# A change to a kernel

A Trainium2 kernel in raw Bass. Each change is traced through the code before it is run; then its result is given, and at the end why.

## The inputs

From the reference program:

~~~python
D_MODEL = 1024
BATCH = 1
SEQ = 256
DEPTH = 1
CHUNK = 64
SSM_INNER = 1024
SSM_HEAD_DIM = 64
SSM_HEADS = SSM_INNER // SSM_HEAD_DIM
SSM_GROUPS = 2
SSM_STATE = 128
SSM_CONV = 4
SSM_CONV_DIM = SSM_INNER + 2 * SSM_GROUPS * SSM_STATE
LRU_WIDTH = 1024
LRU_BLOCKS = 16
LRU_BLOCK = LRU_WIDTH // LRU_BLOCKS
LRU_CONV = 4
LRU_C = 8.0
FFN_DIM = 3072
FFN_CONV = 3
N_BRANCHES = 2
RMS_EPS = 1e-6
IN_SPLITS = (
    SSM_INNER,
    SSM_INNER + SSM_CONV_DIM,
    SSM_INNER + SSM_CONV_DIM + SSM_HEADS,
    SSM_INNER + SSM_CONV_DIM + SSM_HEADS + LRU_WIDTH,
    SSM_INNER + SSM_CONV_DIM + SSM_HEADS + 2 * LRU_WIDTH,
)
N_IN = SSM_INNER + SSM_CONV_DIM + SSM_HEADS + 2 * LRU_WIDTH + N_BRANCHES * D_MODEL
N_BRANCH = 4
BRANCH_W = D_MODEL // 2
DN_HEADS = 4
DN_DK = BRANCH_W // DN_HEADS
DN_DV = BRANCH_W // DN_HEADS
DN_CHUNK = 64
CONV_W = 4
GM_GROUPS = 4
GM_CH = BRANCH_W // GM_GROUPS
GM_CHUNK = 128
SW_HEADS = 8
SW_KV_HEADS = 2
SW_HD = BRANCH_W // SW_HEADS
def setup_inputs(seed=0):
    out = dict(first_inputs(seed))
    for name, value in second_inputs(seed + 1).items():
        if name != "x":
            out[name + "_2"] = value
    return out
def setup_inputs(seed=0):
    import zlib
    import numpy as np
    out = dict(_drawn_inputs(seed))
    spreads = {}
    factors = {'lru_br': 27.634,
     'lru_bi': 8.0,
     'gate_b': 7.344,
     'ffn_conv_b': 2.719,
     'norm_mem_2': 8.0,
     'gm_norm_2': 15.675,
     'sinks_2': 42.408,
     'a_log_2': 4.158,
     'dt_bias_2': 3.186,
     'dn_norm_2': 8.0,
     'spatial_b_2': 8.0}
    for name, (base, spread) in spreads.items():
        noise = np.random.default_rng([zlib.crc32(name.encode()), seed]).standard_normal(out[name].shape)
        drawn = base * np.exp(spread * noise) if base else spread * noise
        out[name] = __import__('jax').numpy.asarray(drawn.astype(out[name].dtype))
    for name, factor in factors.items():
        out[name] = (out[name] * factor).astype(out[name].dtype)
    return out
~~~

## The kernel

This version passes the check below. Parts that the changes do not touch are left out, as marked.

~~~python
from contextlib import ExitStack
import numpy as np
import concourse.bass as bass
from concourse import mybir
F = mybir.dt.float32
R = mybir.dt.float32r
BF = mybir.dt.bfloat16
I32 = mybir.dt.int32
ALU = mybir.AluOpType
ACT = mybir.ActivationFunctionType
AX = mybir.AxisListType
MUL, ADD, SUB, MAX, MIN = ALU.mult, ALU.add, ALU.subtract, ALU.max, ALU.min
P = 128
T = 256
D = 1024
EPS = 1e-6
# ... lines 17 to 121 left out
        self.sem, self.n, self.at = sem, 0, {}
    def now(self, *event):
        self.n += 1
        self.at[event] = self.n
        return self.sem, 1
    def of(self, *event):
        return self.sem, self.at.get(event, 1) if Tally.counting else self.at[event]
    def also(self, *event):
        self.at[event] = self.n
# ... lines 131 to 136 left out
    def activation(self, *a, **k):
        return self
# ... lines 139 to 174 left out
    def until(self, t):
        while self.t < t:
            yield
# ... lines 178 to 189 left out
    bank, n = {}, 0
# ... lines 191 to 221 left out
    before, had = {}, {}
    for name, b in bank.items():
        before[name] = had.get(b)
        had[b] = name
    return bank, before
BANK, BEFORE = bank_table()
# ... lines 228 to 233 left out
T_SW = [(179, 181, 190)] + [(191 + 4 * n, 193 + 4 * n, 194 + 4 * n) for n in range(7)]
SPLIT_AT = {3: 1, 1: 0, 2: 1, 0: 0}
SW_ORDER = [(i, a) for i in range(4) for a in range(2)]
# ... lines 237 to 243 stand in the diff
    DN_SEQ += [(f"inv{_l}{_h}", "D") for _h in range(2)]
for _l in (32, 64):
    DN_SEQ += [(f"qt{_l}{_h}", "A") for _h in range(2)] + [(f"cq{_l}{_h}", "A") for _h in range(2)]
    DN_SEQ += [(f"inv{_l}{_h}", "D") for _h in range(2)]
# ... lines 248 to 254 stand in the diff
def build_program(nc, ws, par, con, masks, bd, rows, swt, xin, xtok, min_, post, decay, gates2, out):
    ctx = ExitStack()
    with ctx:
# ... lines 258 to 265 left out
        PB = [ctx.enter_context(nc.psum_tensor(f"bank{i}", [P, 512], F)) for i in range(8)]
# ... lines 267 to 274 left out
        def pc(name, i=0, n=1):
            return parT[:, POFF[name] + i:POFF[name] + i + n]
# ... lines 277 to 281 left out
        def ar(kb, *shape):
            n = 1
            for k in shape:
                n *= k
            v = ARENA[:, kb * 256:kb * 256 + n]
            if len(shape) == 2:
                return v.rearrange("p (a b) -> p a b", a=shape[0])
            if len(shape) == 3:
                return v.rearrange("p (a b c) -> p a b c", a=shape[0], b=shape[1])
            return v
# ... lines 292 to 296 left out
        SM = sb("sm", [P, 394])
        NW = SM[:, 304:352].rearrange("p (a b) -> p a b", a=3)
# ... lines 299 to 309 left out
        RAWX = (ar(21, 2, T), ar(23, 2, T))
# ... lines 311 to 327 left out
        POSTW = {"mixpost": ar(76, 1024), "fpost": ar(64, 1024), "post2": ar(70, 1024)}
        MK = ar(40, 4, T)
        MV = ar(48, 2, 512)
        FC = ar(52, 2 * 2, T)
        FF = ar(56, 2, T)
        QKV = ar(0, 12, T)
        SWQt, SWK_ = ar(12, 4, T), ar(16, 1, T)
        SWVt, SWV_ = ar(17, 1, T), ar(18, 2, 128)
        XQ = ar(19, 4, T)
        UV = ar(23, 8, T)
# ... lines 338 to 345 stand in the diff
        M2 = (ar(40, 2, 512), ar(48, 2, 512))
        GTH = (ar(27, 2, 512), ar(31, 2, 512))
        BRB = [[BR[:, w, 1024 * q:1024 * q + 1024].rearrange("p (k t) -> p k t", k=4) for w in range(2)] for q in range(2)]
        YF = {3: XQ, 2: SWQt, 1: UV[:, 0:4, :], 0: QKV[:, 0:4, :]}
        VQ = PX[:, :].rearrange("p (k t) -> p k t", k=4)
        lam = SM[:, 0:40].rearrange("p (a b) -> p a b", a=5)
        sp2 = SM[:, 40:48]
        hbr, hbi, hgb = SM[:, 48:56], SM[:, 56:64], SM[:, 64:80]
        aneg, nsp4, an2 = SM[:, 80:81], SM[:, 88:96], SM[:, 81:82]
        cols_dt = SM[:, 96:160].rearrange("p (a b) -> p a b", a=4)
        dtr, adt, acs = (DTR[0:16, i, :] for i in range(3))
# ... lines 357 to 362 stand in the diff
            return PB[bank][:, T * j:T * j + T]
        def two(bank):
            return PB[bank][:, :].rearrange("p (k t) -> p k t", k=2)
        def heads(bank):
            return PB[bank][:, :].rearrange("p (h e) -> p h e", h=4)
# ... lines 368 to 378 left out
        a_sq, d_add, p_norm, d_rs = tally("norm_square"), tally("norm_add"), tally("norm_sum"), tally("norm_rsqrt")
        d_f, a_hh, d_hl, g_hl = tally("normed"), tally("h_hi"), tally("h_lo"), tally("h_lo2")
        a_ev, d_ev = tally("evac_act"), tally("evac_dve")
        a_cv, d_cv, a_silu = tally("conv_first"), tally("conv_taps"), tally("conv_silu")
# ... lines 383 to 393 left out
        p_rw, a_rw, d_rw, g_rw = tally("rows_pe"), tally("rows_act"), tally("rows_dve"), tally("rows_pool")
        p_dn, a_dn, d_dn = tally("dn_pe"), tally("dn_act"), tally("dn_dve")
# ... lines 396 to 420 left out
        def row_stats(kind, tt):
            s = SM[:, 364 + 14 * kind + 7 * tt:371 + 14 * kind + 7 * tt]
            return [s[:, 0:2]] + [s[:, i:i + 1] for i in range(2, 7)]
# ... lines 424 to 431 stand in the diff
                c, u = UNITS[q]
                e.dma_start(RAW[q % NR][:, :], ws[c, :, 1024 * u:1024 * u + 1024]).then_inc(s_raw[q % NR], 16)
            fetch(0)
# ... lines 435 to 442 left out
            for q in range(NR, NU):
# ... lines 444 to 460 left out
                if q == LAST["gmu2"]:
                    e.wait_ge(*d_rw.of("beta"))
                    e.wait_ge(*a_rw.of("eg"))
                    e.dma_start(gates2[0], ROW[0:4, 0, :]).then_inc(s_gates[0], 16)
                    e.dma_start(gates2[1:3].rearrange("i h t -> h i t"), ROW[4:8, 1:3, :]).then_inc(s_gates[0], 16)
# ... lines 466 to 468 left out
                if q == LAST["dnq0"] + NS + NR:
                    e.wait_ge(*a_ev.of("free", "mv", 1))
                    e.dma_start(swtT, swt).then_inc(s_sp, 16)
# ... lines 472 to 478 stand in the diff
            for tt in range(2):
                for c in range(2):
                    e.wait_ge(*d_ns.of("x", "post2", tt, c))
                    e.dma_start(out[:, tt, halves(c)], XT[:, tt, halves(c)]).then_inc(s_out, 16)
            e.wait_ge(s_out, 64)
        def pe_program(e):
# ... lines 485 to 489 left out
            def mm(o, l, r, st=True, sp=True):
                return e.matmul(o, l, r, start=st, stop=sp, skip_group_check=True)
# ... lines 492 to 529 left out
            def turned(name, u, k0, xh, xl, first, last, tokens=(0, 1)):
                wh, wl = weights(u, 2)
                for tt in tokens:
                    if first:
                        bank_free((pair(name), tt))
                    o, sl = PB[BANK[pair(name), tt]][:, :], slice(128 * tt, 128 * tt + 128)
# ... lines 536 to 568 left out
            def turn_rows(tag, tt):
                def turn():
                    e.wait_ge(*a_ns.of("scaled", tag, tt, 0))
                    e.wait_ge(*d_ns.of("scaled", tag, tt, 1))
                    if tt == 0:
                        for b in (0, 3):
                            bank_free(("turn", tag, b))
                    for k in range(8):
                        m = tr(PB[TURN_BANK[tag][k // 2]][:, T * (k % 2) + 128 * tt:T * (k % 2) + 128 * tt + 128],
                               XS[:, tt, 128 * k:128 * k + 128])
                    m.then_inc(*p_ht.now(tag, tt))
                return turn
            def column_sums(bank, col, tiles, first, last):
                for k, t in enumerate(tiles):
                    for hf in range(2):
                        m = mm(PB[bank][:, col + hf:col + hf + 1], t[:, 128 * hf:128 * hf + 128], ones[:, 0:1],
                               first and k == 0 and hf == 0, last and k == len(tiles) - 1)
                return m
            def spread(bank, at, c, first):
                for hf in range(2):
                    m = mm(PB[bank][:, at + 128 * hf:at + 128 * hf + 128], NW[:, 0, c + hf:c + hf + 1].to_broadcast([P, P]),
                           ident, first and hf == 0)
                return m
# ... lines 592 to 652 left out
            def lru_lane():
                for k in range(8):
# ... lines 655 to 662 left out
                    mm(PB[7][:, T:512], bdT[:, 8 + k, :], XC[:, k, :]).then_inc(*p_lru.now(k))
# ... lines 664 to 670 left out
                m.then_inc(*p_rw.now("cols"))
                yield
            def dn_lane():
                q_, k_, v_ = QKV[:, 0:4, :], QKV[:, 4:8, :], QKV[:, 8:12, :]
                def bank(name):
                    n = DN_AT[name]
                    if n >= 3 and DN_SEQ[n - 3][0] not in ("kt1", "vt0", "vt1"):
                        e.wait_ge(*dn_emptied(DN_SEQ[n - 3][0]))
                    return PB[dn_bank(name)]
                def prods(name, hf, l, r):
                    ps = bank(name)
                    for h in range(4):
                        m = mm(ps[:, 128 * h:128 * h + 128], l[:, hf, h, :], r[:, hf, h, :])
                    m.then_inc(*p_dn.now(name))
                def turn(name, tiles):
                    ps = bank(name)
# ... lines 687 to 713 stand in the diff
                    yield from walk.until(170 + 2 * h)
                    if h == 0:
                        e.wait_ge(*d_dn.of("vt1"))
# ... lines 717 to 725 stand in the diff
                    e.wait_ge(*d_dn.of("strict", hf))
                    ps = PB[dn_bank(f"tl{hf}")]
                    for h in range(4):
                        m = tr(ps[:, 128 * h:128 * h + 128], DLT[:, hf, h, :])
                    m.then_inc(*p_dn.now(f"tl{hf}"))
                Q = WK[4]
                for level, d, dT, d2, d2T in dn_levels():
                    for hf in range(2):
# ... lines 734 to 739 left out
                        else:
                            e.wait_ge(*a_dn.of(f"sq{level - 1}{hf}t"))
# ... lines 742 to 770 left out
                U, W_ = WK[0], WK[1]
# ... lines 772 to 777 left out
                S = WK[2][:, 0, :, :]
                for c in range(4):
                    hf, r = c // 2, slice(64 * (c % 2), 64 * (c % 2) + 64)
                    if c > 0:
                        yield from walk.until(197 + 2 * c)
                        e.wait_ge(*d_dn.of("s", c))
                        ps = bank(f"vn{c}")
                        for h in range(4):
                            m = mm(ps[r, 128 * h:128 * h + 128], W_[:, hf, h, r], S[:, h, :])
                        m.then_inc(*p_dn.now(f"vn{c}"))
                    yield from walk.until(198 + 2 * c)
                    e.wait_ge(*(d_dn.of(f"vn{c}") if c else a_dn.of("w1")))
                    if c < 3:
                        ps = bank(f"kv{c}")
                        for h in range(4):
                            m = mm(ps[:, 128 * h:128 * h + 128], KT[r, hf, h, :], U[r, hf, h, :])
                        m.then_inc(*p_dn.now(f"kv{c}"))
# ... lines 795 to 820 stand in the diff
                e.wait_ge(*a_gm.of("sq"))
                e.wait_ge(*d_ev.of("dn_ba"))
                column_sums(7, 0, [VQ[:, g, :] for g in range(4)], True, True).then_inc(*p_gm.now("sum"))
                yield from walk.until(170)
                e.wait_ge(*d_rs.of("gm"))
                for hf in range(2):
                    m = mm(PB[7][:, 128 * hf:128 * hf + 128], NW2[:, 0, hf:hf + 1].to_broadcast([P, P]), ident, hf == 0)
                m.then_inc(*p_gm.now("row"))
                for n in range(2):
                    yield from walk.until(171 + n)
                    e.wait_ge(*(a_gm.of("vt", 0) if n else d_gm.of("v", 3)))
                    for g in range(4):
                        m = tr(PB[7][:, 128 * g:128 * g + 128], UV[:, 4 + g, 128 * n:128 * n + 128])
                    m.then_inc(*p_gm.now("vt", n))
                for gp in range(2):
                    yield from walk.until(173 + gp)
                    if gp == 0:
                        e.wait_ge(*d_gm.of("ws"))
                        e.wait_ge(*a_gm.of("vt", 1))
# ... lines 840 to 875 left out
            def sw_lane():
# ... lines 877 to 882 left out
                m.then_inc(*p_sw.now("vt"))
                for n, (i, a_) in enumerate(SW_ORDER):
                    r = slice(64 * a_, 64 * a_ + 64)
                    kt, q = SWK_[r, 0, :], SWQt[r, i, :]
                    yield from walk.until(T_SW[n][0])
                    if n == 0:
                        e.wait_ge(*d_sw.of("vt"))
# ... lines 890 to 893 left out
                    mm(PB[6][:, 128:384], q[:, 128:256], kt, False, True).then_inc(*p_sw.now("s", i, a_))
# ... lines 895 to 902 left out
                    mm(o[:, 0:T], SWV_[:, 0, r], pt[:, 0:T], True, False)
                    mm(o[:, 128:T], SWV_[:, 1, r], pt[:, T:384], False, True).then_inc(*p_sw.now("o", i, a_))
                yield
# ... lines 906 to 912 stand in the diff
                    for j in range(2):
                        for tt in range(2):
                            k = 2 * q + j
# ... lines 916 to 975 left out
            def down_rows(u, j, tt):
                wh, wl = weights(u, 2)
                sl = slice(128 * tt, 128 * tt + 128)
# ... lines 979 to 1051 left out
        def act_program(e):
# ... lines 1053 to 1058 left out
            def act(o, i, f, bias=0.0, scale=1.0):
                return e.activation(o, i, f, bias=bias, scale=scale)
# ... lines 1061 to 1118 left out
            def conv_lane():
# ... lines 1120 to 1138 left out
                for i in range(6):
                    yield from walk.until(151 + 2 * i)
                    e.wait_ge(*d_cv.of(f"dnq{i}"))
                    qk = QKV[:, 2 * i:2 * i + 2, :]
# ... lines 1143 to 1147 left out
            def ssd_lane():
# ... lines 1149 to 1156 left out
                for t in range(4):
                    yield from walk.until(46 + t)
                    sl = slice(2 * t, 2 * t + 2)
# ... lines 1160 to 1162 left out
            def lru_lane():
# ... lines 1164 to 1190 left out
                for q in range(4):
                    yield from walk.until(45 + q)
                    sl = slice(2 * q, 2 * q + 2)
                    e.wait_ge(*d_lru.of("y", q))
                    act(YBh[:, sl, :], XC[:, sl, :], ACT.Copy).then_inc(*a_yb.now(q))
                yield
            def rows_lane():
                yield from walk.until(148)
                act(an2[0:8, :], pc("alog2")[0:8, :], ACT.Exp).then_inc(*a_rw.now("a"))
                chunk_done("dn_ba")
                act(r8[0], half(BANK["dn_ba"], 0)[0:8, :], ACT.Tanh, scale=0.5).then_inc(*a_rw.now("beta"))
                e.wait_ge(*d_rw.of("abs"))
                act(r8[2], r8[2], ACT.Exp, scale=-1.0).then_inc(*a_rw.now("exp"))
                yield from walk.until(153)
                e.wait_ge(*d_rw.of("gc"))
                act(r8[2], r8[1], ACT.Exp).then_inc(*a_rw.now("eg"))
                e.wait_ge(*d_rw.of("kd"))
# ... lines 1208 to 1220 stand in the diff
                    act(ET[:, :, h, :], ET[:, :, h, :], ACT.Exp).then_inc(*a_dn.now("dec", h))
                yield from walk.until(179)
                for hf in range(2):
                    empty(f"tl{hf}", DL[:, hf, :, :])
                for level, d, dT, d2, d2T in dn_levels():
                    for hf in range(2):
                        yield from walk.until(180 + 3 * level + (hf if level < 2 else 0))
                        if level:
                            e.wait_ge(*p_dn.of(f"inv{level - 1}1"))
# ... lines 1230 to 1240 left out
                U, W_ = WK[0], WK[1]
                for hf in range(2):
                    yield from walk.until(194 + hf)
# ... lines 1244 to 1256 stand in the diff
                for i, (a_, b_) in enumerate(spans):
                    m = e.activation(ex[:, a_:b_], ps[:, a_:b_], ACT.Exp, bias=nm[:, i:i + 1], scale=scale, accum_out=sm_[:, i:i + 1])
                m.then_inc(*done)
            def gm_xm_lane():
                yield from walk.until(168)
                e.wait_ge(*a_ev.of("gmu3"))
                act(VQ, UV[:, 4:8, :], ACT.Square).then_inc(*a_gm.now("sq"))
                for n in range(2):
                    yield from walk.until(171 + n)
                    e.wait_ge(*p_gm.of("vt", n))
                    act(PX[:, 512 * n:512 * n + 512], PB[7][:, :], ACT.Copy).then_inc(*a_gm.now("vt", n))
                for h in range(4):
# ... lines 1269 to 1277 left out
                    act(PX[:, 512:1024], PB[7][:, :], ACT.Copy).then_inc(*a_xm.now("pt", h))
# ... lines 1279 to 1313 left out
            def xbc_first(i):
                name = f"xbc{i}"
                if i >= 4:
                    e.wait_ge(*d_ev.of(name))
                    src = [RAWX[i - 4][:, j, :] for j in range(2)]
                else:
                    chunk_done(name)
                    src = [half(BANK[name], j) for j in range(2)]
# ... lines 1322 to 1365 left out
            for q in range(4):
                sl = slice(2 * q, 2 * q + 2)
# ... lines 1368 to 1388 left out
            for q in range(4):
                sl = slice(2 * q, 2 * q + 2)
# ... lines 1391 to 1448 left out
            def split_merged(hf, q):
                sl = slice(4 * hf + 2 * q, 4 * hf + 2 * q + 2)
# ... lines 1451 to 1487 left out
        def dve_program(e):
# ... lines 1489 to 1492 left out
            def tt(o, a, b, op):
                return e.tensor_tensor(o, a, b, op)
            tt_ = tt
            def ts(o, a, s1, op0, s2=None, op1=None):
                if op1 is None:
                    return e.tensor_scalar(o, a, s1, None, op0)
                return e.tensor_scalar(o, a, s1, s2, op0, op1)
            def stt(o, a, s, b, op0, op1):
                return e.scalar_tensor_tensor(out=o, in0=a, scalar=s, in1=b, op0=op0, op1=op1)
            def chunk_done(name):
                e.wait_ge(*unit.of(LAST[name]))
            def taps(name, tiles, w, nt, n):
                for s in range(1, n):
                    for j, (src, o, i) in enumerate(tiles):
# ... lines 1507 to 1510 left out
                        m = stt(o[:, s:T], src[:, 0:T - s], pc(w, (n - 1 - s) * nt + i), o[:, s:T], MUL, ADD)
                        m.then_inc(*(d_cv.now(name) if s == n - 1 and j == len(tiles) - 1 else d_cv.now(name, s, j)))
            def square_adds(tag, sq):
                e.wait_ge(*a_sq.of(tag, 1))
                tt(sq[:, 0:2, :], sq[:, 0:2, :], sq[:, 2:4, :], ADD).then_inc(*d_add.now(tag, 0))
                e.wait_ge(*d_add.of(tag, 0))
# ... lines 1517 to 1525 stand in the diff
                ts(o.bitcast(I32), t.bitcast(I32), -1.0, MUL, float(0x5F3759DF), ADD).then_inc(*d_rs.now(tag, "guess"))
                e.wait_ge(*d_rs.last())
                ts(v, v, -0.5, MUL).then_inc(*d_rs.now(tag, "half"))
                e.wait_ge(*d_rs.last())
                for r in range(3):
                    if n == 2:
                        for i in range(2):
                            c = slice(i, i + 1)
                            if r:
                                e.wait_ge(*d_rs.of(tag, "o", r - 1, i))
                            ts(t[:, c], o[:, c], o[:, c], MUL, v[:, c], MUL).then_inc(*d_rs.now(tag, "t", r, i))
                        for i in range(2):
                            c = slice(i, i + 1)
                            e.wait_ge(*d_rs.of(tag, "t", r, i))
                            ts(o[:, c], t[:, c], 1.5, ADD, o[:, c], MUL).then_inc(
                                *(d_rs.now(tag) if r == 2 and i == 1 else d_rs.now(tag, "o", r, i)))
                    else:
                        tt(t, o, o, MUL).then_inc(*d_rs.now(tag, "oo", r))
                        e.wait_ge(*d_rs.last())
                        tt(t, t, v, MUL).then_inc(*d_rs.now(tag, "t", r))
                        e.wait_ge(*d_rs.last())
                        stt(o, t, 1.5, o, ADD, MUL).then_inc(*(d_rs.now(tag) if r == 2 else d_rs.now(tag, "o", r)))
                        if r < 2:
                            e.wait_ge(*d_rs.last())
# ... lines 1550 to 1651 left out
            def ssd_lane():
# ... lines 1653 to 1707 left out
                for t in range(4):
                    yield from walk.until(45 + t)
                    sl = slice(2 * t, 2 * t + 2)
# ... lines 1711 to 1727 left out
            def lru_lane():
# ... lines 1729 to 1739 left out
                for q in range(4):
                    yield from walk.until(37 + 2 * q)
                    sl = slice(2 * q, 2 * q + 2)
# ... lines 1743 to 1754 left out
                for q in range(4):
                    yield from walk.until(47 + q)
                    sl = slice(2 * q, 2 * q + 2)
# ... lines 1758 to 1760 left out
            def rows_lane():
# ... lines 1762 to 1766 left out
                ts(r8[0], r8[0], 0.5, MUL, 0.5, ADD).then_inc(*d_rw.now("beta"))
                e.wait_ge(*d_ev.of("dn_ba"))
                yield from softplus(d_rw, 148, r8[1], r8[1], [r8[2], r8[3], r8[4]], a_rw.of("exp"))
                ts(r8[2], r8[1], an2[0:8, :], MUL).then_inc(*d_rw.now("g"))
                e.wait_ge(*d_rw.last())
                e.wait_ge(*g_rw.of("keep"))
                e.tensor_tensor_scan(r8[1], r8[5], r8[2], 0.0, MUL, ADD).then_inc(*d_rw.now("gc"))
                yield from walk.until(153)
                g4 = ROW[0:8, 1, :].rearrange("p (c t) -> p c t", c=4)
                e.wait_ge(*d_rw.of("gc"))
                tt(ROW[0:8, 3, :].rearrange("p (c t) -> p c t", c=4), g4[:, :, 63:64].to_broadcast([8, 4, 64]), g4,
                   SUB).then_inc(*d_rw.now("kd"))
                yield from walk.until(155)
                e.wait_ge(*p_rw.of("cols"))
                e.tensor_copy(dc, PB[6][:, 0:64].rearrange("p (q a b) -> p q a b", q=4, a=2)).then_inc(*d_rw.now("dc"))
                e.wait_ge(*d_rw.of("dc"))
                ts(ngc, dc[:, 1, :, :], -1.0, MUL).then_inc(*d_rw.now("ngc"))
                tt(bge, dc[:, 0, :, 0:4], dc[:, 2, :, 4:8], MUL).then_inc(*d_rw.now("bge"))
                yield
            def dn_lane():
                v_of = dn_bank
                MASKS = {n: cn(n).unsqueeze(1).to_broadcast([P, 4, P]) for n in ("strict", "b16", "b32", "b64")}
                idb = ident.unsqueeze(1).to_broadcast([P, 4, P])
                Q = WK[4]
# ... lines 1791 to 1823 stand in the diff
                    tt(QKV[:, h, :], QKV[:, h, :], BG[:, 8 + h, :], MUL).then_inc(*d_dn.now("qg", h))
                yield from walk.until(178)
                e.wait_ge(*d_dn.of("lb", 3, 1))
                for hf in range(2):
                    tt(DLT[:, hf, :, :], DLT[:, hf, :, :], MASKS["strict"], MUL).then_inc(*d_dn.now("strict", hf))
                yield from walk.until(179)
                for hf in range(2):
                    e.wait_ge(*a_dn.of(f"tl{hf}"))
                    tt(WK[0][:, hf, :, :], DL[:, hf, :, :], MASKS["b16"], MUL).then_inc(*d_dn.now("db", hf))
                for hf in range(2):
                    e.wait_ge(*d_dn.of("strict", hf))
                    tt(WK[1][:, hf, :, :], DLT[:, hf, :, :], MASKS["b16"], MUL).then_inc(*d_dn.now("dtb", hf))
# ... lines 1836 to 1850 left out
                U, S = WK[0], WK[2][:, 0, :, :]
                for c in range(4):
                    hf, r = c // 2, slice(64 * (c % 2), 64 * (c % 2) + 64)
                    if c > 0:
                        yield from walk.until(197 + 2 * c)
                        e.wait_ge(*p_dn.of(f"vn{c}"))
# ... lines 1857 to 1859 left out
                    if c == 0:
                        e.wait_ge(*p_dn.of("kv0"))
                        e.tensor_copy(S, heads(v_of("kv0"))).then_inc(*d_dn.now("kv0"))
                        d_dn.also("s", 1)
                    elif c < 3:
                        e.wait_ge(*p_dn.of(f"o{c}"))
                        for h in range(4):
# ... lines 1867 to 1882 stand in the diff
                for i, (a_, b_) in enumerate(spans):
                    m = e.tensor_reduce(mx[:, i:i + 1], ps[:, a_:b_], AX.X, MAX)
                return m, mx, nm
            def gm_xm_lane():
# ... lines 1887 to 1889 left out
                tt(swtT, swtT, INCL[:, :].unsqueeze(1).to_broadcast([P, 4, P]), MUL).then_inc(*d_gm.now("ws"))
# ... lines 1891 to 1893 left out
                e.wait_ge(*p_gm.of("row"))
                for g in range(4):
                    stt(UV[:, 4 + g, :], UV[:, 4 + g, :], pc("gmn", g), PB[7][:, 0:T], MUL, MUL).then_inc(*d_gm.now("v", g))
                for gp in range(2):
# ... lines 1898 to 1900 left out
                    tt(u, u, two(7), MUL).then_inc(*d_gm.now("y", gp))
# ... lines 1902 to 1924 left out
                e.tensor_copy(SWV_, PB[6][:, 0:T].rearrange("p (a b) -> p a b", a=2)).then_inc(*d_sw.now("vt"))
# ... lines 1926 to 1959 left out
            e.tensor_copy(ROWR, PB[7][:, 0:T]).then_inc(*d_const.now("row"))
# ... lines 1961 to 1968 left out
            def xbc_taps(i):
                name = f"xbc{i}"
                src = [half(BANK[name], j) for j in range(2)]
                if i >= 4:
# ... lines 1973 to 1975 left out
                    src = [tmp[:, j, :] for j in range(2)]
# ... lines 1977 to 2053 left out
            for name in MIDDLE[6:]:
                walk.cols(name)
                i = int(name[-1]) if name[-1].isdigit() else 0
                sl = slice(2 * i, 2 * i + 2)
# ... lines 2058 to 2064 left out
            def split_merged(hf, q):
                sl = slice(4 * hf + 2 * q, 4 * hf + 2 * q + 2)
                e.wait_ge(*a_m2.of(hf, q))
                stt(Hl[:, sl, :], two(3 + q), 0.5, Hh[:, sl, :].bitcast(F), MUL, SUB).then_inc(*d_acc.now("lo", hf, q))
            for at, n in enumerate(ORDER):
                for hf in range(2):
# ... lines 2071 to 2084 left out
                    for tk in range(2):
                        src, o, ga = PB[BANK[name, tk]][:, :], M2[hf][:, tk, :], GTH[hf][:, tk, :]
# ... lines 2087 to 2108 left out
        def pool_program(e):
            walk = Walk(lambda q: None)
            def tt(o, a, b, op):
                return e.tensor_tensor(o, a, b, op)
# ... lines 2113 to 2116 left out
            def mem_low(use, behind):
                e.wait_ge(*lo.of(behind))
                for q in range(4):
                    sl = slice(2 * q, 2 * q + 2)
                    e.wait_ge(*a_mh.of(use, q))
                    tt(Hl[:, sl, :], MEMF[:, sl, :], Hh[:, sl, :].bitcast(F), SUB).then_inc(*g_mh.now(use, q))
# ... lines 2123 to 2128 left out
            def lru_lane():
                tr, ti = SC0, SC1
                for q in range(4):
                    yield from walk.until(36 + 2 * q)
                    sl = slice(2 * q, 2 * q + 2)
                    e.wait_ge(*a_lru.of("root"))
                    tt(ti[:, sl, :], ti[:, sl, :], XC[:, sl, :], MUL).then_inc(*g_lru.now("bx", q))
# ... lines 2136 to 2142 left out
                yield
            def dn_lane():
                for h in range(4):
# ... lines 2146 to 2151 stand in the diff
                        e.tensor_scalar(ET[:, hf, h, :], BG[:, 4 + h, 128 * hf:128 * hf + 128], ngc[:, hf, 4 + h:5 + h], None,
                                        ADD).then_inc(*g_dn.now("diff", h, hf))
                    for hf in range(2):
                        e.wait_ge(*g_dn.of("diff", h, hf))
                        m = tt(ET[:, hf, h, :], ET[:, hf, h, :], maskD[:, :], ADD)
# ... lines 2157 to 2303 left out
~~~

## The check

Each version is built for the chip and then run in the instruction-level simulator with its race detector on. The run must end, and the outputs must be finite and agree with the reference within bounds. A version can fail by a data race, a semaphore race, a deadlock, NaN or inf, wrong values, a read of memory that it has not written, or a refusal by the build. The simulator fills memory that was never written with NaN and refuses most reads of bytes that still belong to an earlier tile.

## Change 1, to the kernel above

~~~diff
--- before.py
+++ after.py
@@ -237,7 +237,7 @@
 POST_BANK = {"mixpost": [[3, 4], [5, 6]], "fpost": [[4, 5], [6, 7]],
              "post2": [[BANK[f"w2o{c}", tt] for c in range(2)] for tt in range(2)]}
 TURN_BANK = {"fpre": [7, 0, 3, 4], "pre2": [3, 0, 4, 5]}
-DN_SEQ = [("nq", "D")] + [(f"row{i}", "D") for i in range(4)] + [("kt0", "D"), ("vt0", "D"), ("kt1", "D"), ("vt1", "D")]
+DN_SEQ = [("kt0", "D"), ("kt1", "D"), ("nq", "D"), ("vt0", "D"), ("vt1", "D")]
 DN_SEQ += [("tl0", "A"), ("tl1", "A")]
 for _l in range(3):
     DN_SEQ += [(f"sq{_l}{_h}{_w}", "A") for _h in range(2) for _w in ("n", "t") if _l < 2 or _w == "n"]
@@ -248,7 +248,7 @@
 DN_SEQ += [(f"{_w}{_h}", "A") for _h in range(2) for _w in ("u", "w")]
 for _c in range(4):
     DN_SEQ += ([(f"vn{_c}", "D")] if _c else []) + ([(f"kv{_c}", "D")] if _c < 3 else []) + [(f"o{_c}", "A")]
-DN_SEQ += [("no", "D"), ("orow0", "D"), ("orow1", "D")]
+DN_SEQ += [("ot0", "D"), ("ot1", "D")]
 DN_AT = {name: n for n, (name, _) in enumerate(DN_SEQ)}
 def dn_bank(name):
     return 3 + (DN_AT[name] + 1) % 3
@@ -338,8 +338,9 @@
         XZ, SZ, GZ, DZ = ar(31, 4, T), ar(35, 4, T), ar(44, 2, T), ar(52, 4, T)
         ROW = ar(56, 6, T)
         KT, VB, KBE = ar(62, 2, 4, 128), ar(66, 2, 4, 128), ar(70, 2, 4, 128)
-        DSQ = ar(62, 8, T)
+        OTK, ONT = ar(70, 2, 4, 128), ar(66, 2, 4, 128)
         ET = ar(74, 2, 4, 128)
+        QSQ = ar(74, 4, T)
         swtT, rowT = ar(46, 4, 128), ar(39, T)
         DL, DLT = (bdT[:, 8 * i:8 * i + 8, :].rearrange("p (a h) e -> p a h e", a=2) for i in range(2))
         WK = [ar(kb, 2, 4, 128) for kb in (4, 8, 78, 82, 86)]
@@ -357,6 +358,9 @@
         r8 = [ROW[0:8, i, :] for i in range(6)]
         dc = SM[:, 160:224].rearrange("p (q a b) -> p q a b", q=4, a=2)
         ngc, bge = SM[:, 224:240].rearrange("p (a b) -> p a b", a=2), SM[:, 240:248].rearrange("p (a b) -> p a b", a=2)
+        KSUM, QEPS, OSUM = (SM[:, i:i + 8] for i in (0, 8, 16))
+        VBS, KINV, KTS = (SM[:, i:i + 8].rearrange("p (a b) -> p a b", a=2) for i in (24, 32, 40))
+        HDNN = SM[:, 393:394]
         DLAST = SM[:, 256:272].rearrange("p (h c) -> p h c", h=4)
         NSINK = SM[:, 272:280]
         def half(bank, j):
@@ -424,8 +428,6 @@
         def halves(c):
             return slice(512 * c, 512 * c + 512)
         def dn_emptied(name):
-            if name in ("nq", "no"):
-                return d_rs.of({"nq": "dnq", "no": "dno"}[name], "v")
             return (a_dn if dict(DN_SEQ)[name] == "A" else d_dn).of(name)
         def sp_program(e):
             def fetch(q):
@@ -472,7 +474,7 @@
                     for j in range(2):
                         e.dma_start(rowT[32 * j:32 * j + 1, :], rows[:, T * j:T * j + T]).then_inc(s_sp, 16)
                 if q == FIRST["gt2_0_0"] + NS + NR:
-                    e.wait_ge(*d_dn.of("orow1"))
+                    e.wait_ge(*d_dn.of("y", 1))
                     e.dma_start(POSTW["post2"], post[2]).then_inc(s_post["post2"], 16)
                 e.wait_ge(*lo.of(q - NR))
                 fetch(q)
@@ -687,27 +689,17 @@
                     for h, t in enumerate(tiles):
                         m = tr(ps[:, 128 * h:128 * h + 128], t)
                     m.then_inc(*p_dn.now(name))
+                for hf in range(2):
+                    yield from walk.until(161 + hf)
+                    e.wait_ge(*a_silu.of("dnq3"))
+                    turn(f"kt{hf}", [k_[:, h, 128 * hf:128 * hf + 128] for h in range(4)])
                 yield from walk.until(163)
-                ps = dn_bank("nq")
-                e.wait_ge(*a_dn.of("sq", 1))
-                for t in range(8):
-                    m = column_sums(ps, 2 * t, [DSQ[:, t, :]], t == 0, t == 7)
+                e.wait_ge(*a_dn.of("sq"))
+                for h in range(4):
+                    m = column_sums(dn_bank("nq"), 2 * h, [QSQ[:, h, :]], h == 0, h == 3)
                 m.then_inc(*p_dn.now("nq"))
-                for i in range(4):
-                    yield from walk.until(164 + i // 2)
-                    if i % 2:
-                        yield
-                    if i == 0:
-                        e.wait_ge(*d_rs.of("dnq"))
-                    bank(f"row{i}")
-                    for j in range(2):
-                        m = spread(dn_bank(f"row{i}"), T * j, 4 * i + 2 * j, j == 0)
-                    m.then_inc(*p_dn.now(f"row{i}"))
                 for hf in range(2):
-                    yield from walk.until(166 + 2 * hf)
-                    e.wait_ge(*d_dn.of("row3"))
-                    turn(f"kt{hf}", [k_[:, h, 128 * hf:128 * hf + 128] for h in range(4)])
-                    yield from walk.until(167 + 2 * hf)
+                    yield from walk.until(164 + 2 * hf)
                     e.wait_ge(*a_silu.of("dnq5"))
                     turn(f"vt{hf}", [v_[:, h, 128 * hf:128 * hf + 128] for h in range(4)])
                 for h in range(4):
@@ -717,9 +709,8 @@
                     elif h == 3:
                         e.wait_ge(*d_dn.of("at", 0, 1))
                     for hf in range(2):
-                        for w in range(2):
-                            m = mm(PB[3 + h % 3][:, 256 * hf + 128 * w:256 * hf + 128 * w + 128], k_[:, h, 128 * hf:128 * hf + 128],
-                                   (k_, q_)[w][:, h, 128 * hf:128 * hf + 128])
+                        sl = slice(128 * hf, 128 * hf + 128)
+                        m = mm(two(3 + h % 3)[:, hf, :].rearrange("p (w e) -> p w e", w=2), k_[:, h, sl], QKV[:, h:h + 5:4, sl])
                     m.then_inc(*p_dn.now("kk", h))
                 yield from walk.until(179)
                 for hf in range(2):
@@ -795,26 +786,17 @@
                         yield
                     ps = bank(f"o{c}")
                     for h in range(4):
-                        o = ps[:, 64 * h:64 * h + 64]
+                        o = ps[r, 128 * h:128 * h + 128]
                         if c > 0:
-                            mm(o, S[:, h, :], QKV[:, h, 64 * c:64 * c + 64], h == 0, False)
-                        m = mm(o, U[r, hf, h, :], ET[r, hf, h, r], c == 0 and h == 0, True)
+                            mm(o, QKV[:, h, 64 * c:64 * c + 64], S[:, h, :], h == 0, False)
+                        m = mm(o, ET[r, hf, h, r], U[r, hf, h, :], c == 0 and h == 0, True)
                     m.then_inc(*p_dn.now(f"o{c}"))
-                yield from walk.until(207)
-                e.wait_ge(*a_dn.of("osq"))
-                bank("no")
-                for h in range(4):
-                    m = column_sums(dn_bank("no"), 2 * h, [ROW[:, h, :]], h == 0, h == 3)
-                m.then_inc(*p_dn.now("no"))
                 yield from walk.until(208)
-                e.wait_ge(*d_rs.of("dno"))
                 for i in range(2):
                     if i:
                         yield
-                    bank(f"orow{i}")
-                    for j in range(2):
-                        m = spread(dn_bank(f"orow{i}"), T * j, 4 * i + 2 * j, j == 0)
-                    m.then_inc(*p_dn.now(f"orow{i}"))
+                    e.wait_ge(*d_dn.of("on", 1))
+                    turn(f"ot{i}", [ONT[:, n % 2, 2 * i + n // 2, :] for n in range(4)])
                 yield
             def gm_xm_lane():
                 yield from walk.until(169)
@@ -906,7 +888,7 @@
             def turn_merged(hf):
                 e.wait_ge(*d_acc.of("acc", 3, hf, 1))
                 if hf == 0:
-                    e.wait_ge(*d_dn.of("orow1"))
+                    e.wait_ge(*d_dn.of("y", 1))
                 for q in range(2):
                     if hf == 1:
                         e.wait_ge(*d_acc.of("lo", 0, q))
@@ -1208,13 +1190,20 @@
                 act(r8[3], r8[3], ACT.Exp).then_inc(*a_rw.now("kd"))
                 yield
             def dn_lane():
+                def head_squares(src, o, sums, hf, done):
+                    for h in range(4):
+                        m = e.activation(o[:, hf, h, :], src[:, h, :], ACT.Square, accum_out=sums[:, 4 * hf + h:4 * hf + h + 1])
+                    m.then_inc(*done)
                 def empty(name, o):
                     e.wait_ge(*p_dn.of(name))
                     act(o, heads(dn_bank(name)), ACT.Copy).then_inc(*a_dn.now(name))
                 yield from walk.until(161)
-                for i in range(2):
-                    e.wait_ge(*a_silu.of(f"dnq{2 * i + 1}"))
-                    act(DSQ[:, 4 * i:4 * i + 4, :], QKV[:, 4 * i:4 * i + 4, :], ACT.Square).then_inc(*a_dn.now("sq", i))
+                e.wait_ge(*a_silu.of("dnq1"))
+                act(QSQ, QKV[:, 0:4, :], ACT.Square).then_inc(*a_dn.now("sq"))
+                yield from walk.until(162)
+                for hf in range(2):
+                    e.wait_ge(*p_dn.of(f"kt{hf}"))
+                    head_squares(heads(dn_bank(f"kt{hf}")), VB, KSUM, hf, a_dn.now("ksq", hf))
                 for h in range(4):
                     yield from walk.until(169 + 2 * h)
                     e.wait_ge(*g_dn.of("seg", h))
@@ -1244,13 +1233,14 @@
                     empty(f"u{hf}", U[:, hf, :, :])
                     empty(f"w{hf}", W_[:, hf, :, :])
                 for c in range(4):
+                    hf, r = c // 2, slice(64 * (c % 2), 64 * (c % 2) + 64)
                     yield from walk.until(198 + 2 * c)
                     e.wait_ge(*p_dn.of(f"o{c}"))
-                    act(QKV[:, 0:4, 64 * c:64 * c + 64], PB[dn_bank(f"o{c}")][:, 0:T].rearrange("p (h t) -> p h t", h=4),
-                        ACT.Copy).then_inc(*a_dn.now(f"o{c}"))
-                yield from walk.until(205)
-                e.wait_ge(*a_dn.of("o3"))
-                act(ROW[:, 0:4, :], QKV[:, 0:4, :], ACT.Square).then_inc(*a_dn.now("osq"))
+                    act(OTK[r, hf, :, :], heads(dn_bank(f"o{c}"))[r, :, :], ACT.Copy).then_inc(*a_dn.now(f"o{c}"))
+                    if c % 2 == 1:
+                        yield from walk.until(199 + 2 * c)
+                        e.wait_ge(*a_dn.of(f"o{c}"))
+                        head_squares(OTK[:, hf, :, :], KT, OSUM, hf, a_dn.now("osq", hf))
                 yield
             def softmax_exp(ex, ps, spans, which, scale, done):
                 mx, nm, sm_, es = soft_stats(which)
@@ -1517,9 +1507,11 @@
                 e.wait_ge(*a_sq.of(tag, 2))
                 tt(sq[:, 0:2, :], sq[:, 0:2, :], sq[:, 4:6, :], ADD).then_inc(*d_add.now(tag, 1))
             def rsqrt(tag, rows3, bank, n, total, summed):
+                e.wait_ge(*summed)
+                ts(rows3[:, 1, 0:n], PB[bank][:, 0:n], 1.0 / total, MUL, EPS, ADD).then_inc(*d_rs.now(tag, "v"))
+                newton(tag, rows3, n)
+            def newton(tag, rows3, n):
                 o, v, t = (rows3[:, i, 0:n] for i in range(3))
-                e.wait_ge(*summed)
-                ts(v, PB[bank][:, 0:n], 1.0 / total, MUL, EPS, ADD).then_inc(*d_rs.now(tag, "v"))
                 e.wait_ge(*d_rs.last())
                 ts(t.bitcast(I32), v.bitcast(I32), 1, ALU.logical_shift_right).then_inc(*d_rs.now(tag, "shift"))
                 e.wait_ge(*d_rs.last())
@@ -1791,33 +1783,47 @@
                 def update(name, hf, op):
                     e.wait_ge(*p_dn.of(name))
                     tt(Q[:, hf, :, :], Q[:, hf, :, :], heads(v_of(name)), op).then_inc(*d_dn.now(name))
+                def by_token(o, src, s):
+                    return tt(o, src, s.unsqueeze(2).to_broadcast([P, 4, 128]), MUL)
+                yield from walk.until(162)
+                ts(HDNN, pc("dnn"), 0.5, MUL).then_inc(*d_dn.now("hdnn"))
+                e.wait_ge(*d_rw.of("bge"))
+                for hf in range(2):
+                    e.wait_ge(*p_dn.of(f"kt{hf}"))
+                    by_token(KBE[:, hf, :, :], heads(v_of(f"kt{hf}")), bge[:, hf, :]).then_inc(*d_dn.now("kbe", hf))
                 yield from walk.until(163)
-                rsqrt("dnq", NW, v_of("nq"), 16, 1, p_dn.of("nq"))
-                for i in range(4):
-                    yield from walk.until(164 + i // 2)
-                    qk = QKV[:, 2 * i:2 * i + 2, :]
-                    e.wait_ge(*p_dn.of(f"row{i}"))
-                    stt(qk, qk, 128.0 ** -0.5 if i < 2 else 1.0, two(v_of(f"row{i}")), MUL, MUL).then_inc(*d_dn.now(f"row{i}"))
+                e.wait_ge(*p_dn.of("nq"))
+                ts(QEPS.rearrange("p (f h) -> p f h", f=2), PB[v_of("nq")][:, 0:8].rearrange("p (h f) -> p f h", f=2),
+                   128 * EPS, MUL, 128 * EPS * EPS, ADD).then_inc(*d_dn.now("nq"))
+                e.wait_ge(*a_dn.of("ksq", 1))
+                ts(NW[:, 1, 0:8], KSUM, EPS, ADD).then_inc(*d_rs.now("dnk", "v"))
+                newton("dnk", NW, 8)
+                kr, kv = (NW[:, i, 0:8].rearrange("p (a b) -> p a b", a=2) for i in range(2))
+                e.wait_ge(*d_rs.of("dnk"))
+                stt(VBS, kv, -2.0, kr, MUL, MUL).then_inc(*d_dn.now("norm"))
+                tt(KINV, kr, kr, MUL).then_inc(*d_dn.now("kinv"))
+                e.wait_ge(*d_dn.of("norm"))
+                tt(VBS, VBS, dc[:, 0, :, 0:4], MUL).then_inc(*d_dn.now("vbs"))
+                e.wait_ge(*d_dn.of("kinv"))
+                tt(KTS, KINV, dc[:, 3, :, 4:8], MUL).then_inc(*d_dn.now("kts"))
+                e.wait_ge(*d_dn.of("kts"))
                 for hf in range(2):
-                    yield from walk.until(166 + 2 * hf)
-                    pv = heads(v_of(f"kt{hf}"))
-                    e.wait_ge(*p_dn.of(f"kt{hf}"))
-                    e.wait_ge(*d_rw.of("bge"))
-                    tt(KT[:, hf, :, :], pv, dc[:, 3, hf, 4:8].unsqueeze(2).to_broadcast([P, 4, 128]), MUL)
-                    tt(KBE[:, hf, :, :], pv, bge[:, hf, :].unsqueeze(2).to_broadcast([P, 4, 128]), MUL).then_inc(*d_dn.now(f"kt{hf}"))
-                    yield from walk.until(167 + 2 * hf)
+                    by_token(KT[:, hf, :, :], heads(v_of(f"kt{hf}")), KTS[:, hf, :]).then_inc(*d_dn.now(f"kt{hf}"))
+                for hf in range(2):
+                    yield from walk.until(164 + 2 * hf)
                     e.wait_ge(*p_dn.of(f"vt{hf}"))
-                    tt(VB[:, hf, :, :], heads(v_of(f"vt{hf}")), dc[:, 0, hf, 0:4].unsqueeze(2).to_broadcast([P, 4, 128]),
-                       MUL).then_inc(*d_dn.now(f"vt{hf}"))
+                    e.wait_ge(*d_dn.of("vbs"))
+                    by_token(VB[:, hf, :, :], heads(v_of(f"vt{hf}")), VBS[:, hf, :]).then_inc(*d_dn.now(f"vt{hf}"))
                 for h in range(4):
                     yield from walk.until(171 + 2 * h)
                     e.wait_ge(*p_dn.of("kk", h))
                     e.wait_ge(*a_dn.of("dec", h))
                     for hf in range(2):
                         kk = PB[3 + h % 3][:, 256 * hf:256 * hf + 256]
-                        tt(DLT[:, hf, h, :], kk[:, 0:128], ET[:, hf, h, :], MUL).then_inc(*d_dn.now("l", h, hf))
+                        ki = KINV[:, hf, h:h + 1]
+                        stt(DLT[:, hf, h, :], kk[:, 128:256], ki, ET[:, hf, h, :], MUL, MUL).then_inc(*d_dn.now("l", h, hf))
                         e.wait_ge(*d_dn.of("l", h, hf))
-                        tt(ET[:, hf, h, :], kk[:, 128:256], ET[:, hf, h, :], MUL).then_inc(*d_dn.now("at", h, hf))
+                        stt(ET[:, hf, h, :], kk[:, 0:128], ki, ET[:, hf, h, :], MUL, MUL).then_inc(*d_dn.now("at", h, hf))
                         tt(DLT[:, hf, h, :], DLT[:, hf, h, :], BG[:, h, 128 * hf:128 * hf + 128], MUL).then_inc(*d_dn.now("lb", h, hf))
                     e.tensor_copy(DLAST[:, h, :], BG[:, 8 + h, 63:T:64])
                     e.wait_ge(*p_dn.of("kk", h))
@@ -1867,16 +1873,20 @@
                             m = stt(S[:, h, :], S[:, h, :], DLAST[:, h, c:c + 1], PB[v_of(f"kv{c}")][:, 128 * h:128 * h + 128], MUL, ADD)
                         m.then_inc(*d_dn.now(f"kv{c}"))
                         d_dn.also("s", c + 1)
-                yield from walk.until(207)
-                rsqrt("dno", NW, v_of("no"), 8, 128, p_dn.of("no"))
-                yield from walk.until(208)
+                yield from walk.until(206)
+                e.wait_ge(*a_dn.of("osq", 1))
+                e.wait_ge(*d_dn.of("nq"))
+                stt(NW[:, 1, 0:8], OSUM, 1.0 / 128, QEPS, MUL, ADD).then_inc(*d_rs.now("dno", "v"))
+                newton("dno", NW, 8)
+                e.wait_ge(*d_rs.of("dno"))
+                for hf in range(2):
+                    by_token(ONT[:, hf, :, :], OTK[:, hf, :, :], NW[:, 0, 4 * hf:4 * hf + 4]).then_inc(*d_dn.now("on", hf))
+                yield from walk.until(209)
                 for i in range(2):
-                    o2 = QKV[:, 2 * i:2 * i + 2, :]
-                    e.wait_ge(*p_dn.of(f"orow{i}"))
-                    stt(o2, o2, pc("dnn"), two(v_of(f"orow{i}")), MUL, MUL).then_inc(*d_dn.now(f"orow{i}"))
-                    e.wait_ge(*d_dn.of(f"orow{i}"))
+                    sl = slice(2 * i, 2 * i + 2)
+                    e.wait_ge(*p_dn.of(f"ot{i}"))
                     e.wait_ge(*d_ev.of("dnz1"))
-                    stt(o2, o2, 0.5, DZ[:, 2 * i:2 * i + 2, :], MUL, MUL).then_inc(*d_dn.now("y", i))
+                    stt(QKV[:, sl, :], two(v_of(f"ot{i}")), HDNN, DZ[:, sl, :], MUL, MUL).then_inc(*d_dn.now("y", i))
                 yield
             def row_max(ps, spans, which, scale, sink):
                 mx, nm, sm_, es = soft_stats(which)
@@ -2146,6 +2156,7 @@
                     yield from walk.until(166 + 2 * h)
                     if h == 0:
                         e.wait_ge(s_gates[1], 16)
+                        e.wait_ge(*p_dn.of("nq"))
                         e.wait_ge(*d_rw.of("ngc"))
                         e.wait_ge(*g_const.of("maskD"))
                     for hf in range(2):
~~~

### Trace

1. Hunks in order.
 - DN_SEQ: the four rows go and kt0, kt1, nq, vt0, vt1 lead. `no`/`orow` become `ot0`, `ot1`. Banks 3 to 5 rotate anew.
 - Buffers: OTK over KBE (70), ONT over VB (66), QSQ over ET (74). New columns SM[0:48] and SM[393].
 - `dn_emptied` loses its nq/no case. The sp wait moves from `orow1` to `("y", 1)`.
 - PE: raw-k turns, q sums only, a fused kk matmul, a token-major `o`, and the turns `ot`. `turn_merged` waits on `("y", 1)`.
 - ACT: QSQ, `ksq`, OTK copies, `osq`.
 - DVE: `newton` split out, per-token scalings, a new tail.
 - Pool: a wait on `p_dn.of("nq")`.

2. Banks. `3 + (n+1) % 3` gives kt0→4, kt1→5, nq→3, vt0→4, vt1→5, tl0→3, tl1→4. kk uses 3, 4, 5, 3. kk0 waits `d_dn.of("vt1")`, which follows nq, kt and vt on DVE's tally, so all three banks are drained. The first tl waits `strict`, which follows `lb 3 1` and hence every kk read.

3. Is vt0 safe over kt0? n=3 looks back to kt0, so PE waits `d_dn.of("kt0")`. That KT write comes after `newton("dnk")`, which DVE starts only after `a_dn.of("ksq", 1)`. ACT's read of bank 4 is therefore covered too.

4. Is vt1 safe over kt1? n=4 looks back to kt1, but `not in ("kt1", "vt0", "vt1")` still excludes kt1, so `bank` emits no wait. ACT's read of bank 5 is covered through kt0. DVE's read of bank 5 for `KT[:, 1]` is the very next DVE instruction after kt0's, and no printed wait covers it. PE writes vt1 at tick 166, while DVE reads at tick 163. Between ticks PE consumes weight units, and the `lo` halves may come from DVE after tick 163, which would order the two. Those lines are left out, so this stays a real risk, neither closed nor proven.

5. kt0 and kt1 are also read by two engines. ACT does `head_squares(heads(dn_bank(...)))` and DVE does `by_token(KBE..., heads(...))`, each behind `p_dn.of(f"kt{hf}")` and neither behind the other. Both are reads, so no bytes can be changed by their order. The Trainium skill (PSUM) says that two engines on one bank and quadrant collide on silicon, reads against reads included. Whether the simulator's detector counts two reads is not shown. This is the second open risk.

6. Earlier occupants of banks 3 to 5 at ticks 161 to 163 are in part in the left-out bank table, and those of arena 74 to 78 at tick 161 in part in other left-out lines. No fault can be read off there.

7. SBUF reuse.
 - QSQ/ET: ACT writes, PE sums and signals nq, and Pool now waits `p_dn.of("nq")` before `diff`. Closed.
 - VB takes `ksq` scratch. DVE's VB write comes after `ksq 1`.
 - KT takes `osq` scratch. For hf 0 it follows o1, and PE issues kv1 before o1 in loop order; matmuls complete in program order, per the Trainium skill on TensorE. For hf 1 it follows o3, after kv2.
 - OTK over KBE: o0's completion follows the w matmuls that read KBE.
 - ONT over VB comes after `osq 1`.
 - `post2` lands on OTK at 70 to 74. Its wait on y1 follows both `on` reads.
 - HDNN at 393 lies inside `[P, 394]`; row_stats ends at 364+14+7+7=392 exclusive. SM[0:48] overlaps `lam` and `sp2`, which belong to the much earlier LRU ticks; their last readers are not all printed.

8. Algebra. After Newton, v is -0.5(sum+EPS), so `kv * -2 * kr` is the norm n. With u = ũ/n the system needs L'_ij = beta_i (k_i·k_j) kr_j² dec, right side n·beta·v, and for w beta·e^g·k. KINV sits on partition j of DLT, VBS is n·beta, and KBE uses raw k. KT gets kinv times decay and ET gets kinv. All agree.
 For q, the scale s² is 1/(128(sum+EPS)). Dividing EPS by it gives 128·EPS·sum+128·EPS², which is QEPS. Its f·4+h layout matches OSUM's 4·hf+h.

9. Fused kk. `QKV[:, h:h+5:4, sl]` gives planes 0,4 for h=0, 1,5 for h=1 and 3,7 for h=3: q then k. DVE takes 128:256 for DLT and 0:128 for ET, as needed. N is 256, inside one bank.

10. `o{c}`. The output is `ps[r, 128h:...]`, 64 partitions from 0 or 64. For c=0, h=0 starts and clears the two quadrants; h=1 to 3 overwrite where bits are clear. For c=1 to 3 the q·S matmul starts at h=0 and the ET matmul accumulates. ACT reads only the rows r, so nothing unwritten is read.
 `ot{i}` slot n is head 2i+n//2, token half n%2, matching `two`. Its `bank` waits are a_dn o2 for ot0 and d_dn vn3 for ot1.

11. Same-engine reads. VBS waits `norm`, KT waits `kts`, VB waits `vbs`, the KINV products wait through `kts`, and HDNN (earliest on d_dn) is covered by `d_dn.of("nq")` at tick 206. `newton` begins with `d_rs.last()`. Operands are legal: each stt has at most one PSUM input, and ACT and DVE do the PSUM reads.

12. Could it lock? kt at PE 161 needs silu dnq3 from ACT 157. `ksq` at ACT 162 needs kt1 at PE 162. nq at PE 163 needs `sq` at ACT 161. DVE 163 needs nq and `ksq`, and vt0 at PE 164 needs DVE 163. At the end o3, osq 1, `on`, `ot`, y run forward. No cycle appears.

13. Weighing. The algebra, aliases and flags hold. The riskiest access is vt1's write into bank 5 in step 4, followed by the shared reads in step 5. Either would fail as a data race. The first would be closed only by waits in the left-out lines, such as those of the unit-by-unit exchange between PE and DVE. The likelier forecast is a narrow pass, with a data race as the alternative.

Verdict before the run: it passes the check (chance of passing: 57 in 100).

### Result

The version failed with a data race.

~~~text
PsumBankConflict: PSUM bank conflict (core 0): DVE READ(bank4) and the earlier Activation READ(bank4) both use PSUM bank 4, partitions 0-31, and nothing orders them: the earlier instruction is Activation instruction #509 and engine DVE is only synchronized with Activation instructions through #505.
Prior Instruction I-1774 : ACT Activation out=[dt.float32@t_arena_set+17280:[[23040, 128], [1, 128]], dt.float32@t_sm_set+3:[[394, 128], [1, 1]]] in=[dt.float32@bank4_set+384:[[512, 128], [1, 128]], 0, 1, 0] func=ActivationFunctionType.Square  update:S[s_dn_act]++1
Current Instruction I-3809 : DVE TensorTensor wait:S[s_dn_pe]>=1 out=[dt.float32@t_arena_set+17920:[[23040, 128], [1, 512]]] in=[dt.float32@bank4_set:[[512, 128], [1, 512]], dt.float32@t_sm_set+240:[[394, 128], [1, 4], [0, 128]]] op=AluOpType.mult  update:S[s_dn_dve]++1
~~~

## Trying a fix

Step 5 found it: DVE's I-3809, the `KBE` read of bank 4, waits only `s_dn_pe`, while ACT's I-1774 squares head 3 there. DVE must read behind `ksq`, which its tick 163 wait supplies. Step 4's missing `kt1` wait is mended too.

~~~diff
--- before.py
+++ after.py
@@ -677,5 +677,5 @@
                 def bank(name):
                     n = DN_AT[name]
-                    if n >= 3 and DN_SEQ[n - 3][0] not in ("kt1", "vt0", "vt1"):
+                    if n >= 3 and DN_SEQ[n - 3][0] not in ("vt0", "vt1"):
                         e.wait_ge(*dn_emptied(DN_SEQ[n - 3][0]))
                     return PB[dn_bank(name)]
@@ -1788,8 +1788,4 @@
                 yield from walk.until(162)
                 ts(HDNN, pc("dnn"), 0.5, MUL).then_inc(*d_dn.now("hdnn"))
-                e.wait_ge(*d_rw.of("bge"))
-                for hf in range(2):
-                    e.wait_ge(*p_dn.of(f"kt{hf}"))
-                    by_token(KBE[:, hf, :, :], heads(v_of(f"kt{hf}")), bge[:, hf, :]).then_inc(*d_dn.now("kbe", hf))
                 yield from walk.until(163)
                 e.wait_ge(*p_dn.of("nq"))
@@ -1797,4 +1793,8 @@
                    128 * EPS, MUL, 128 * EPS * EPS, ADD).then_inc(*d_dn.now("nq"))
                 e.wait_ge(*a_dn.of("ksq", 1))
+                e.wait_ge(*d_rw.of("bge"))
+                for hf in range(2):
+                    e.wait_ge(*p_dn.of(f"kt{hf}"))
+                    by_token(KBE[:, hf, :, :], heads(v_of(f"kt{hf}")), bge[:, hf, :]).then_inc(*d_dn.now("kbe", hf))
                 ts(NW[:, 1, 0:8], KSUM, EPS, ADD).then_inc(*d_rs.now("dnk", "v"))
                 newton("dnk", NW, 8)
~~~

Both `KBE` reads now follow the existing wait for `ksq` 1, so ACT has left banks 4 and 5 before DVE reads either. PE writes `vt1` only after DVE's `kt1` read. The moved reads add no wait on ACT, and the `kt1` wait ends one DVE instruction after the `kt0` wait that already stands, so a deadlock is unlikely. What remains is a fault in the later ticks that the first stop hid. Chance of passing: 77 in 100.

The patched version passed the check.

The run confirms the order of the reads and that the wait for `kt1` brings no deadlock; it was not run on a chip, and the `kt1` hunk, never tested alone, is not proven needed. "waits only `s_dn_pe`" omits the `bge` wait, on DVE's own tally. The patch cures the fault. It gives up `KBE` at tick 162: both halves now also wait for `nq`, which neither needs, and half 0 waits for `ksq` 1 as well. By the code, waiting at tick 162 for `ksq` of each half should also serve.

## Why change 1 failed

The deciding rule, in the message and in the Trainium skill (PSUM), is that two engines may not use one bank and quadrant at once, two reads included. In the kernel before the change DVE alone read the kt banks, for KT and KBE; the change adds ACT's `ksq` reads, and no wait orders them against DVE's `KBE` reads. Were the two reads to overlap on a chip, `PSUM_COLLISION` and wrong data would be the expected outcome.

The trace in hindsight. Step 5 found the exact pair and then left it open. It said "Both are reads, so no bytes can be changed by their order", which is false as reassurance: the skill it cited says colliding reads mostly return wrong data. It also said that whether the detector counts two reads is not shown, which is true of the printed check. With the skill's rule and the two `p_dn.of(f"kt{hf}")` waits, neither of which orders one reader after the other, the collision hazard could still be read off before the run and deserved the greater weight.

Step 13 then ranked step 4 above it and forecast a narrow pass, which was wrong. Step 4's gap is visible too, but no run reported it, and left-out waits might order the two accesses. The patched version does not have that gap: it drops `kt1` from the list, so PE waits for `d_dn.of("kt1")`. In the kernel before the change the entry three places after `kt1` was `tl1`, which takes its bank through `dn_bank` and never reaches the skip; kk0's wait on `vt1` already covered that bank.

To carry over. When a change gives a PSUM bank a second reading engine, check that, where they share a quadrant, one engine's read is ordered after the other's, directly or through other waits, and not merely that both wait for the writer. Reads that overlap in one bank and quadrant collide. When a rotation list is reordered, recompute which entries a hard-coded skip list exempts.
